# A change to a kernel

A Trainium2 kernel in raw Bass. Each change is traced through the code before it is run; then its result is given, and at the end why.

## The inputs

From the reference program:

~~~python
D_MODEL = 1024
BATCH = 1
SEQ = 256
DEPTH = 2
GRID_W = 64
CTX_LEN = 256
HEAD_DIM = 64
A_HEADS = 4
A_VDIM = 2 * HEAD_DIM
A_WIDTH = A_HEADS * A_VDIM
B_HEADS = 8
B_KV_HEADS = 2
B_REP = B_HEADS // B_KV_HEADS
B_WIDTH = B_HEADS * HEAD_DIM
A_Q_COLS = A_HEADS * 2 * HEAD_DIM
A_K_COLS = A_HEADS * 2 * HEAD_DIM
A_V_COLS = A_WIDTH
B_Q_COLS = B_HEADS * HEAD_DIM
B_K_COLS = B_KV_HEADS * HEAD_DIM
B_V_COLS = B_KV_HEADS * HEAD_DIM
IN_COLS = A_Q_COLS + A_K_COLS + A_V_COLS + B_Q_COLS + B_K_COLS + B_V_COLS
IN_SPLITS = (A_Q_COLS,
             A_Q_COLS + A_K_COLS,
             A_Q_COLS + A_K_COLS + A_V_COLS,
             A_Q_COLS + A_K_COLS + A_V_COLS + B_Q_COLS,
             A_Q_COLS + A_K_COLS + A_V_COLS + B_Q_COLS + B_K_COLS)
MIX_WIDTH = A_WIDTH + B_WIDTH
CONV_WIDTH = 3
MLP_HIDDEN = 4 * D_MODEL
ROPE_THETA = 10000.0
ROPE_FREQS = HEAD_DIM // 4
Q_BLOCK = 128
N_EVEN = (DEPTH + 1) // 2
N_ODD = DEPTH // 2
N_MOD = 6
EPS = 1e-6
DEPTH_2 = 1
def setup_inputs(seed=0):
    out = dict(first_inputs(seed))
    for name, value in second_inputs(seed + 1).items():
        if name != "x":
            out[name + "_2"] = value
    return out
def setup_inputs(seed=0):
    import zlib
    import numpy as np
    out = dict(_drawn_inputs(seed))
    spreads = {}
    factors = {'diff_lambda': 8.0,
     'diff_subln_g': 8.0,
     'q_norm_g': 8.0,
     'k_norm_g': 8.0,
     'conv_b': 8.0,
     'moba_q_gain_2': 5.832,
     'moba_k_gain_2': 4.59,
     'ffn_norm_g_2': 8.0,
     'peer_w_q_2': 3.982,
     'peer_sub_keys_2': 3.956,
     'peer_u_2': 4.364,
     'peer_v_2': 3.966}
    for name, (base, spread) in spreads.items():
        noise = np.random.default_rng([zlib.crc32(name.encode()), seed]).standard_normal(out[name].shape)
        drawn = base * np.exp(spread * noise) if base else spread * noise
        out[name] = __import__('jax').numpy.asarray(drawn.astype(out[name].dtype))
    for name, factor in factors.items():
        out[name] = (out[name] * factor).astype(out[name].dtype)
    return out
~~~

## The kernel

This version passes the check below. Parts that the changes do not touch are left out, as marked.

~~~python
from contextlib import ExitStack, contextmanager
import numpy as np
import concourse.bass as bass
from concourse import mybir
F32 = mybir.dt.float32
F32R = mybir.dt.float32r
U32 = mybir.dt.uint32
ALU = mybir.AluOpType
ACT = mybir.ActivationFunctionType
AX_X = mybir.AxisListType.X
P = 128
T = 256
D = 1024
KC = D // P
RING = 4
TRIP = 8
UNIT = 1024
ALPHA = 4.0 ** 0.25
LAM_INIT = 0.2
EPS = 1e-6
# ... lines 21 to 23 left out
TOPK = 16
# ... lines 25 to 29 left out
HOT_BANKS = 3
# ... lines 31 to 50 stand in the diff
FIRST_UNIT = {}
N_UNITS = 0
# ... lines 53 to 62 stand in the diff
SPLIT_IN_SLOT = [sum(IS_SPLIT[v] for v in range(_u % RING, _u + 1, RING)) for _u in range(N_UNITS)]
PARAM = {}
N_PARAM = 0
for _name, _n in (("c", 16), ("ada_b0", 48), ("ada_b1", 48), ("ln_g", 32), ("ln_b", 32), ("mix_g", 8),
                  ("ffn_g", 8), ("conv_w", 24), ("conv_b", 8), ("subln_g", 1), ("qn_g", 1), ("kn_g", 1),
                  ("mq_g", 1), ("mk_g", 1)):
    PARAM[_name] = N_PARAM
# ... lines 70 to 84 stand in the diff
FIRST_ORDER = (0, 4, 1, 5, 2, 6, 3, 7)
# ... lines 86 to 93 stand in the diff
    return 4 * min(GROUPS, -(-4 * (k + 1) // 5))
EARLY_BANKS = (4, 5, 0, 1)
A_MAPS = 2 * 4
MAPS = A_MAPS + 2 * 8
HEADS_AT = 15
# ... lines 99 to 102 left out
    def add(self, k=1):
        self.n += k
        return self.now()
    def now(self):
        return self.n if self.i is None else self.i * self.per + self.n
@contextmanager
def rolled(eng, trips, counts):
    was = {c: c.n for c, _ in counts}
    with eng.Fori(0, trips) as i:
# ... lines 112 to 114 left out
        for c, per in counts:
# ... lines 116 to 123 stand in the diff
            t = ctx.enter_context(nc.sbuf_tensor(name, shape, dt))
            at[name] = nc.sbuf_base - 4 * int(np.prod(shape[1:]))
            return t
        def rounded(name, like, shape, skip=0):
            return nc.alloc_sbuf_tensor_at(name, shape, F32R, offset=at[like] + 4 * skip)
        def sem(name):
            return ctx.enter_context(nc.semaphore(name))
# ... lines 131 to 133 left out
        late = sb("late", [P, 4096])
        resid = sb("resid", [P, 2, D])
        h = sb("h", [P, KC, T])
        par = sb("par", [P, N_PARAM])
# ... lines 138 to 144 stand in the diff
        ring_lo = rounded("ring_lo", "ring", [P, RING, UNIT])
# ... lines 146 to 153 left out
        def param(name, k=0, n=1):
            a = PARAM[name] + k
            return par[:, a:a + n]
        def const(name, n=P):
            return cst[:, CONST[name]:CONST[name] + n]
        def area(at, *shape):
            size = int(np.prod(shape))
            a = arena[:, at:at + size]
            if len(shape) == 2:
                a = a.rearrange("p (a b) -> p a b", b=shape[1])
            if len(shape) == 3:
                a = a.rearrange("p (a b c) -> p a b c", b=shape[1], c=shape[2])
            return a
        g_rows = [area(19456, 2, D), area(25600, 2, D)]
# ... lines 168 to 170 left out
        sq = area(23552, KC, T)
# ... lines 172 to 177 left out
        vare = area(29696, 2, 512)
# ... lines 179 to 213 left out
        QUARTER = 3 * N_EXP * T // 4
# ... lines 215 to 221 stand in the diff
        lamb = late[:, 3464:3720].rearrange("p (a n) -> p a n", a=4)
# ... lines 223 to 244 left out
        ps = ctx.enter_context(nc.psum_tensor("ps", [P, 8, 512], F32))
# ... lines 246 to 257 left out
        units_begun = sem("units_begun")
        full = [sem(f"full{b}") for b in range(8)]
        emptied = [sem(f"emptied{b}") for b in range(8)]
        params_in = sem("params_in")
# ... lines 262 to 269 stand in the diff
        h_act = sem("h_act")
        gate_rows_in = [sem(f"gate_rows_in{l}") for l in range(2)]
# ... lines 272 to 284 left out
        squared = sem("squared")
        var_ready = sem("var_ready")
        std_ready = sem("std_ready")
        centred = sem("centred")
        qk_ready = sem("qk_ready")
# ... lines 290 to 301 left out
        row_ready = sem("row_ready")
# ... lines 303 to 317 left out
        def unit_hi(act, u, i=None):
            s = u % RING
            act.wait_ge(landed[s], at_trip(i, 16 * TRIP // RING, 16 * (u // RING + 1)))
            act.activation(ring_hi[:, s, :], ring[:, s, :], ACT.Copy).then_inc(hi_ready, 1)
        def unit_lo(eng, u, i=None):
            s = u % RING
            eng.wait_ge(hi_ready, at_trip(i, TRIP, SPLIT_NO[u]))
            eng.tensor_tensor(ring_lo[:, s, :], ring[:, s, :], ring_hi[:, s, :],
                              ALU.subtract).then_inc(lo_ready[s], 1)
        block = ctx.enter_context(nc.Block())
        @block.tensor
        def _(pe):
            fills = [Count() for _ in range(8)]
            n_squared = Count()
            def start_fill(b):
                if fills[b].i is not None:
                    assert fills[b].n > 0
                if fills[b].n:
                    pe.wait_ge(emptied[b], fills[b].now())
# ... lines 337 to 340 left out
            def split_unit(u, i=None):
                pe.wait_ge(hi_ready, at_trip(i, TRIP, SPLIT_NO[u]))
                return ring_hi[:, u % RING, :], ring_lo[:, u % RING, :]
            def wait_unit_lo(u, i=None):
                pe.wait_ge(lo_ready[u % RING], at_trip(i, TRIP // RING, SPLIT_IN_SLOT[u]))
# ... lines 346 to 488 left out
            for g in range(EARLY_ADA // 4):
# ... lines 490 to 492 left out
                else:
# ... lines 494 to 537 stand in the diff
                one(6, const("rot_2d"), rope_s[t % 2].rearrange("p a b -> p (a b)")[:, 0:n], ps[:, 6, 0:n])
            def head_squares(t):
                pe.wait_ge(squared, n_squared.add())
# ... lines 541 to 561 left out
            def projections():
                for n, (t, half) in enumerate(PROJ_TILES):
# ... lines 564 to 567 left out
                    k_tile(PROJ_UNIT[n], lambda kc: hcat[:, kc, T if pair else 0:2 * T], 4 + t % 2, at=T * half,
                           done=tile_done(n) is not None)
                    if tile_done(n) is not None:
                        if t >= 1:
                            rotate(t - 1)
                        if 1 <= t <= 3:
# ... lines 574 to 581 stand in the diff
                    n = 13 + k4
                    w = unit(PROJ_UNIT[n])
                    for k2 in range(2):
                        kc = 2 * k4 + k2
                        for tt in range(4):
                            m = pe.matmul(ps[:, tt, :], hcat[:, kc, tt * P:(tt + 1) * P], w[:, k2 * 512:(k2 + 1) * 512],
                                          start=kc == 0, stop=kc == KC - 1)
                            if k2 == 0 and tt == 0:
                                m.then_inc(units_begun, 1)
                            elif kc == KC - 1:
# ... lines 592 to 599 stand in the diff
                start_fill(6)
                for tt in range(4):
                    for kc in range(KC):
                        m = pe.matmul(ps[:, 6, tt * P:(tt + 1) * P], hcat[:, kc, tt * P:(tt + 1) * P],
                                      w[:, kc * P:(kc + 1) * P], start=kc == 0, stop=kc == KC - 1)
                        if tt == 0 and kc == 0:
# ... lines 606 to 613 stand in the diff
                for k4 in range(4):
                    w_hi, w_lo = split_unit(u + k4)
# ... lines 616 to 632 left out
            def attention(n_maps, scores, keys_of, at_t, values, early=None, late_part=None):
                for m in range(n_maps + 2):
# ... lines 635 to 651 left out
                    if late_part is not None:
# ... lines 653 to 661 stand in the diff
# ... lines 662 to 678 left out
            def values_b(hd):
# ... lines 680 to 686 left out
# ... lines 687 to 692 stand in the diff
# ... lines 693 to 699 left out
            for m in range(MAPS + 3):
                if m < A_MAPS:
# ... lines 702 to 711 stand in the diff
                    pe.wait_ge(emptied[5], fills[5].now())
# ... lines 713 to 716 left out
                if 2 <= m < MAPS + 2:
# ... lines 718 to 720 left out
                    for kt in range(4):
                        t = pe.transpose(ps[:, b, kt * P:(kt + 1) * P], attn[:, m % 2, kt * P:(kt + 1) * P],
# ... lines 723 to 729 stand in the diff
# ... lines 730 to 732 left out
            def out_rows(stage, x_hi, x_lo, order, ready_at):
# ... lines 734 to 737 left out
# ... lines 738 to 745 stand in the diff
            out_rows("attn_out", mix_hi, mix_lo, MIX_ORDER, lambda kc: MIX_TILES_AT[kc])
            n_hid = Count()
            def mlp(l):
                u0 = FIRST_UNIT[f"mlp{l}"]
# ... lines 750 to 752 left out
                def down_up(j, i=None):
                    wait_hi, wait_lo = hid_waits()
                    rows_unit(u0 + 4 + 2 * j, hid_hi[:, j % 4, :], hid_lo[:, j % 4, :], wait_hi, wait_lo, i, first=j == 0)
# ... lines 756 to 777 left out
            h_tiles("conv_in", 8, h_hi_1)
            with rolled(pe, 2, [(fills[4], 4), (fills[5], 4)]) as i:
                for n in range(8, 16):
                    h_tile(FIRST_UNIT["conv_in"] + n, h_hi_1, 4 + n % 2, i)
# ... lines 782 to 950 left out
        def _(act):
            drains = {4: Count(), 5: Count()}
            steps = Count()
            act.dma_start(par[:, :], params).then_inc(params_in, 16)
            for dst, src in ((relb[0:32, :], rel_bias), (oneh[0:32, :], onehot), (dmask[0:8, :], dist_mask),
                             (lamb, lam_in), (cst[:, :], consts), (h[:, :, :], x_t), (z, ctx_t)):
                act.dma_start(dst, src).then_inc(inputs, 16)
# ... lines 958 to 965 stand in the diff
                act.wait_ge(full[b], drains[b].add())
                act.activation(dst, ps[:, b, 0:n], func, **kw).then_inc(emptied[b], 1)
            for g in range(EARLY_ADA // 4):
                act.wait_ge(full[EARLY_BANKS[g]], 1)
                act.activation(early_row[0:2, g, :], ps[0:2, EARLY_BANKS[g], :], ACT.Copy).then_inc(
# ... lines 971 to 974 left out
            def roots(n, k=1):
                for _ in range(k):
                    act.wait_ge(var_ready, n_var.add())
                    s = (n_var.n - 1) % 2
                    act.activation(vare[:, s, 0:n], vare[:, s, 0:n], ACT.Sqrt).then_inc(std_ready, 1)
            act.wait_ge(mod_cols, 1)
            for c, src in enumerate((h, z)):
                for kc in range(4, KC):
                    m = act.activation(hcat[:, kc, (1 - c) * T:(2 - c) * T], src[:, kc, :], ACT.Identity,
                                       scale=sc1p[:, kc, c:c + 1], bias=mod[0][:, SH1 + kc, c:c + 1])
# ... lines 985 to 1000 stand in the diff
                    drains[b].add()
                    if t <= 2:
                        act.wait_ge(full[b], drains[b].now())
                        act.activation(sq[:, 2 * t:2 * t + 2, :].rearrange("p a b -> p (a b)"), ps[:, b, :],
# ... lines 1005 to 1015 stand in the diff
# ... lines 1016 to 1030 left out
            def exp_b(m):
                c = m % 4
                act.activation(ps[:, c, :], ps[:, c, :], ACT.Exp, bias=nmax[:, c:c + 1], scale=SCALE,
                               accum_out=sums[:, c:c + 1]).then_inc(exp_ready, 1)
            def evac_ab(k, b):
                hd, qt = divmod(k, 2)
                act.activation(attn_t[:, hd % 2, :, qt * P:(qt + 1) * P],
                               ps[:, b, :].rearrange("p (a b) -> p a b", a=4), ACT.Copy).then_inc(emptied[b], 1)
            for m in range(MAPS + 2):
                if m < MAPS:
                    act.wait_ge(nmax_ready, n_nmax.add())
                    if m < A_MAPS:
# ... lines 1043 to 1054 stand in the diff
                    act.dma_start(bias, toeplitz).then_inc(bias_in, 16)
                    act.dma_start(resid[:, :, :], x_rows.rearrange("t p d -> p t d")).then_inc(x_rows_in, 16)
# ... lines 1057 to 1071 stand in the diff
            def deviation(tt):
# ... lines 1073 to 1142 left out
            def mlp(l):
                u0 = FIRST_UNIT[f"mlp{l}"]
                def hidden(j):
                    b = 4 + j % 2
                    act.wait_ge(full[b], drains[b].add())
                    act.activation(hid[:, j % 4, :], ps[:, b, 0:T], ACT.Relu).then_inc(emptied[b], 1)
# ... lines 1149 to 1154 stand in the diff
                with rolled(act, 7, [(drains[4], 2), (drains[5], 2)]) as i:
# ... lines 1156 to 1279 left out
        def _(dve):
            steps = Count()
            reads = {b: Count() for b in (0, 1, 2, 3, 6, 7)}
            def step(ins):
                ins.then_inc(dve_step, 1)
                steps.add()
            def settle():
                dve.wait_ge(dve_step, steps.now())
            def filled(b):
                dve.wait_ge(full[b], reads[b].add())
# ... lines 1290 to 1300 left out
            dve.wait_ge(act_step, 1)
# ... lines 1302 to 1309 stand in the diff
                                  par[:, bass.ds(PARAM[f"ada_b{l}"] + at, 4)].unsqueeze(2).broadcast_to([P, 4, 2]),
                                  ALU.add).then_inc(emptied[bank], 1)
            for g in range(EARLY_ADA // 4):
# ... lines 1313 to 1342 stand in the diff
            for c, src in enumerate((h, z)):
# ... lines 1344 to 1350 left out
            dve.tensor_tensor(rowbuf[0:8, :], rowbuf[0:8, :], dmask[0:8, :], ALU.add).then_inc(row_ready, 1)
            dve.wait_ge(row_ready, 1)
# ... lines 1353 to 1362 left out
            def variance(b, n=512):
                k = n_rstd.add()
                filled(b)
                dve.tensor_scalar(vare[:, (k - 1) % 2, 0:n], ps[:, b, 0:n], EPS, None, ALU.add).then_inc(var_ready, 1)
                dve.wait_ge(var_ready, k)
                dve.sem_inc(emptied[b], 1)
                return k
# ... lines 1370 to 1423 left out
            def scale_heads(t):
# ... lines 1425 to 1427 left out
# ... lines 1428 to 1433 stand in the diff
# ... lines 1434 to 1441 left out
                if n == 7:
                    inverse_root(heads, 24)
                    dve.sem_inc(rstd_ready, 1)
# ... lines 1445 to 1450 left out
# ... lines 1451 to 1462 stand in the diff
            dve.sem_inc(qk_ready, 1)
# ... lines 1464 to 1526 left out
            def norm_o(f):
# ... lines 1528 to 1533 left out
                dve.sem_inc(emptied[6], 1)
            for m in range(MAPS + 3):
                if m < A_MAPS:
# ... lines 1537 to 1545 stand in the diff
                if 1 <= m <= A_MAPS:
# ... lines 1547 to 1554 stand in the diff
# ... lines 1555 to 1557 left out
# ... lines 1558 to 1568 stand in the diff
# ... lines 1569 to 1686 left out
            def split_hidden(u0):
                def hidden(j):
                    dve.wait_ge(hid_ready, n_hid.add())
                    dve.tensor_copy(hid_hi[:, j % 4, :], hid2[:, j % 4, :]).then_inc(hid_hi_ready, 1)
                    dve.wait_ge(hid_hi_ready, n_hid.now())
                    dve.tensor_tensor(hid_lo[:, j % 4, :], hid2[:, j % 4, :], hid_hi[:, j % 4, :],
                                      ALU.subtract).then_inc(hid_lo_ready, 1)
# ... lines 1694 to 1699 stand in the diff
                        unit_lo(dve, u0 + 2 * j, i)
                hidden(31)
                unit_lo(dve, u0 + 62)
# ... lines 1703 to 1711 stand in the diff
# ... lines 1712 to 1716 left out
            for kc in range(KC):
# ... lines 1718 to 1740 left out
# ... lines 1741 to 1747 stand in the diff
# ... lines 1748 to 1883 left out
            step(dve.tensor_copy(iota16_ps, const("iota16", TOPK)))
# ... lines 1885 to 1949 left out
            dve.tensor_copy(iota_ps, const("iota")).then_inc(iota_ready, 1)
# ... lines 1951 to 2007 left out
        def _(pool):
            def units_lo(stage, trips, which=range(TRIP)):
                with pool.Fori(0, trips) as i:
# ... lines 2011 to 2019 stand in the diff
# ... lines 2020 to 2088 left out
        def _(sp):
# ... lines 2090 to 2093 left out
            with sp.Fori(1, N_UNITS // RING) as r:
                for s in range(RING):
                    sp.wait_ge(units_begun, r * RING + (s + 2 - RING))
                    load(r * RING + s, s)
            for v in range(N_UNITS // RING * RING, N_UNITS):
                sp.wait_ge(units_begun, v + 2 - RING)
# ... lines 2100 to 2103 left out
def _constants():
    c = np.zeros((P, N_CONST), np.float32)
# ... lines 2106 to 2112 stand in the diff
    def rotation(half):
        r = np.zeros((HEAD, HEAD))
        first = f % (2 * half) < half
        r[f[first], f[first] + half] = -1.0
        r[f[~first], f[~first] - half] = 1.0
# ... lines 2118 to 2124 stand in the diff
    t = np.arange(T)
# ... lines 2126 to 2129 left out
    put("cos_2d", np.tile(np.cos(ang), (2, 1)))
    put("sin_2d", np.tile(np.sin(ang), (2, 1)))
    half = HEAD // 2
    inv = np.float32(10000.0) ** (-np.arange(half, dtype=np.float32) / half)
    ang = (t[None].astype(np.float32) * inv[f % half][:, None]).astype(np.float32)
    put("cos_1d", np.tile(np.cos(ang), (2, 1)))
    put("sin_1d", np.tile(np.sin(ang), (2, 1)))
# ... lines 2137 to 2149 left out
    onehot = (np.arange(32)[:, None] == bucket[None]).astype(np.float32)
    mask = np.where(dist < 0, np.float32(MASKED), np.float32(0.0))
    return onehot, np.tile(mask, (8, 1)).astype(np.float32)
def _units(a):
    def tiles(w):
        return w.reshape(KC, P, -1, P).transpose(2, 1, 0, 3).reshape(-1, P, UNIT)
    def wide(w):
        return w.reshape(4, 2, P, -1, 512).transpose(3, 0, 2, 1, 4).reshape(-1, P, UNIT)
# ... lines 2158 to 2170 left out
    gate_b, gate_c, xv = np.split(a["conv_w_in"][0], 3, axis=1)
# ... lines 2172 to 2182 stand in the diff
        tiles(a["ret_w_branch_2"][0]),
        a["moba_w_branch_2"][0].reshape(4, P, 4, 2 * P).transpose(2, 1, 0, 3).reshape(-1, P, UNIT),
        rows(a["w_out_2"][0]), tiles(a["peer_w_q_2"][0]),
        keys.transpose(2, 0, 1).reshape(P, 2, UNIT).transpose(1, 0, 2),
# ... lines 2187 to 2192 stand in the diff
    twice = lambda v: np.tile(v.reshape(-1), 2).reshape(P, 1)
# ... lines 2194 to 2197 left out
    return np.ascontiguousarray(np.concatenate(parts, axis=1))
def kernel(**inputs):
# ... lines 2200 to 2203 left out
    stream = np.empty((N_UNITS, P, UNIT), np.float32)
    at = 0
# ... lines 2206 to 2211 left out
    onehot, dist_mask = _distances()
    arrays = {
        "stream": stream, "x_t": features(a["x"]), "x_rows": np.ascontiguousarray(a["x"].reshape(2, P, D)), "ctx_t": features(a["ctx"]), "params": _params(a),
# ... lines 2215 to 2228 stand in the diff
~~~

## The check

Each version is built for the chip and then run in the instruction-level simulator with its race detector on. The run must end, and the outputs must be finite and agree with the reference within bounds. A version can fail by a data race, a semaphore race, a deadlock, NaN or inf, wrong values, a read of memory that it has not written, or a refusal by the build. The simulator fills memory that was never written with NaN and refuses most reads of bytes that still belong to an earlier tile.

## Change 1, to the kernel above

~~~diff
--- before.py
+++ after.py
@@ -31,20 +31,22 @@
 GATED_UNITS = N_EXP - FIRST_GATED
 ADA_UNITS = 48
 EARLY_ADA = 16
-LATE_ADA = 2 * ADA_UNITS - EARLY_ADA
+ASIDE = 2 * ADA_UNITS - EARLY_ADA
 PROJ_TILES = [(0, 0), (0, 1), (1, 0), (1, 1), (2, 0), (3, 0), (3, 1), (4, 0), (4, 1), (5, 0), (6, 0), (7, 0), (8, 0)]
 N_PROJ = 18
-MID_ADA = 24
-def late_after(n):
-    return range(4 * n // 3, 4 * (n + 1) // 3)
+ASIDE_SLOTS = 4
+ASIDE_PER_PROJ = [1, 1, 1, 1, 3, 1, 1, 1, 1, 3, 3, 3, 3, 3, 3, 3, 3, 5]
+ASIDE_MAPS = 16
+ASIDE_AT_MAP = [*range(8), *range(9, 24, 2)]
+ASIDE_MLP = ASIDE - sum(ASIDE_PER_PROJ) - ASIDE_MAPS
+ASIDE_LEAD = 2
+def aside_after(n):
+    return range(sum(ASIDE_PER_PROJ[:n]), sum(ASIDE_PER_PROJ[:n + 1]))
 def tile_done(n):
     if n < len(PROJ_TILES) and (n + 1 == len(PROJ_TILES) or PROJ_TILES[n + 1][0] != PROJ_TILES[n][0]):
         return PROJ_TILES[n][0]
     return None
-FRONT = []
-for _n in range(N_PROJ):
-    FRONT += [(f"proj{_n}", 1), (f"ada_mid{_n}", len(late_after(_n)))]
-STAGES = [("ada0", EARLY_ADA), *FRONT, ("ada_late", LATE_ADA - MID_ADA), ("attn_out", 8), ("mlp0", 64),
+STAGES = [("ada0", EARLY_ADA), ("proj", N_PROJ), ("attn_out", 8), ("mlp0", 64),
           ("conv_in", 24), ("conv_out", 8), ("mlp1", 64), ("in2_qk", 16), ("in2_v", 12), ("in2_gates", 24),
           ("ret_out", 8), ("moba_out", 4), ("out2", 8), ("peer_q", 16), ("peer_keys", 2),
           ("peer_u", N_EXP), ("peer_v", N_EXP)]
@@ -53,10 +55,8 @@
 for _name, _n in STAGES:
     FIRST_UNIT[_name] = N_UNITS
     N_UNITS += _n
-LATE_UNIT = [FIRST_UNIT[f"ada_mid{_n}"] + _k for _n in range(N_PROJ) for _k in range(len(late_after(_n)))]
-LATE_UNIT += [FIRST_UNIT["ada_late"] + _k for _k in range(LATE_ADA - MID_ADA)]
-PROJ_UNIT = [FIRST_UNIT[f"proj{_n}"] for _n in range(N_PROJ)]
-SPLIT_STAGES = (*(f"ada_mid{_n}" for _n in range(N_PROJ)), "ada_late", "attn_out", "mlp0", "conv_in", "conv_out", "mlp1",
+PROJ_UNIT = [FIRST_UNIT["proj"] + _n for _n in range(N_PROJ)]
+SPLIT_STAGES = ("attn_out", "mlp0", "conv_in", "conv_out", "mlp1",
                 "in2_qk", "in2_v", "in2_gates", "out2", "peer_q", "peer_u", "peer_v")
 IS_SPLIT = [_name in SPLIT_STAGES for _name, _n in STAGES for _ in range(_n)]
 SPLIT_NO = np.cumsum(IS_SPLIT).tolist()
@@ -70,15 +70,16 @@
     N_PARAM += _n
 CONST = {}
 N_CONST = 0
-for _name, _n in (("ident", P), ("of_c", P), ("mean_64", P), ("mean_128", P), ("rot_2d", P), ("rot_1d", P),
-                  ("iota", P), ("iota16", TOPK), ("pair", 8), ("flip", P), ("cos_2d", T), ("sin_2d", T), ("cos_1d", T), ("sin_1d", T)):
+for _name, _n in (("ident", P), ("mean_64", P), ("mean_128", P), ("rot_2d", P), ("rot_1d", P),
+                  ("iota", P), ("iota16", TOPK), ("flip", P), ("cos_2d", T), ("sin_2d", T), ("cos_1d", T), ("sin_1d", T)):
     CONST[_name] = N_CONST
     N_CONST += _n
 DIST = 384
 DEC = 384
 SH1, SC1, G1, SH2, SC2, G2 = range(0, 48, 8)
-LATE_ROW_ORDER = [*range(12), 14, 15, 16, 17, 12, 13, 18, 19]
-LATE_ROWS = [divmod(EARLY_ADA + 4 * _r, ADA_UNITS) for _r in LATE_ROW_ORDER]
+ASIDE_ORDER = [(0, at + k) for at in (G1, SH2, SC2, G2) for k in range(8)]
+ASIDE_ORDER += [(1, at + k) for at in (SH1, SC1, G1, SH2, SC2, G2) for k in range(8)]
+GATE_AT = {7: (0, 0), 31: (0, 1)}
 MIX_ORDER = (4, 5, 0, 1, 6, 2, 3, 7)
 MIX_TILES_AT = {4: 1, 5: 2, 0: 3, 1: 3, 6: 4, 2: 5, 3: 5, 7: 6}
 TURN_ORDER = (0, 1, 4, 5, 2, 3, 6, 7)
@@ -86,8 +87,6 @@
 TURN_BANKS = (6, 7, 0, 1)
 ACT_TILES = 6
 GROUP = 4
-def is_gate_row(at):
-    return at // 8 * 8 in (G1, G2)
 def groups_before(k):
     return range(-(-4 * k // 5), min(GROUPS, -(-4 * (k + 1) // 5)))
 def tokens_gated(k):
@@ -116,8 +115,8 @@
             assert c.n - was[c] == per, (c.n, was[c], per)
     for c, per in counts:
         c.i, c.n = None, was[c] + per * trips
-def build(nc, stream, x_t, x_rows, ctx_t, params, consts, decay, lam_in, rel_bias, onehot, dist_mask, ada_rows, ln_rows,
-          bias_rows, out):
+def build(nc, stream, x_t, x_rows, ctx_t, params, consts, decay, lam_in, rel_bias, onehot, dist_mask, aside_w, c_row, ln_rows,
+          bias_rows, gate_cols, out):
     with ExitStack() as ctx:
         at = {}
         def sb(name, shape, dt=F32):
@@ -138,7 +137,6 @@
         cst = sb("cst", [P, N_CONST])
         mod = [sb(f"mod{l}", [P, 48, 2]) for l in range(2)]
         cact = sb("cact", [P, KC, 2])
-        cact4 = sb("cact4", [P, KC, 4], F32R)
         small = sb("small", [P, 160])
         gate_hi = sb("gate_hi", [P, T])
         gate_lo = sb("gate_lo", [P, T])
@@ -215,7 +213,8 @@
         sco = area(QUARTER, 2, 16, P)
         cand = area(QUARTER + 4096, 8, TOPK * TOPK)
         early_row = area(14336, EARLY_ADA // 4, 512)
-        mod_row = late[:, 2048:3072].rearrange("p (b n) -> p b n", b=2)
+        aside = [area(31744, UNIT), area(25600, UNIT), area(26624, UNIT), late[:, 2048:3072]]
+        c_all = area(28672, UNIT)
         bias = late[:, 0:2048].rearrange("p (h k) -> p h k", h=8)
         rowbuf = late[:, 3072:3072 + DIST]
         relb = late[:, 3456:3464]
@@ -262,8 +261,13 @@
         inputs = sem("inputs")
         bias_in = sem("bias_in")
         cact_ready = sem("cact_ready")
-        cact_hi = sem("cact_hi")
-        cact4_ready = sem("cact4_ready")
+        c_in = sem("c_in")
+        c_all_ready = sem("c_all_ready")
+        aside_in = [sem(f"aside_in{k}") for k in range(ASIDE_SLOTS)]
+        aside_product = sem("aside_product")
+        aside_done = sem("aside_done")
+        gate_column = sem("gate_column")
+        gate_out = sem("gate_out")
         sin_ready = sem("sin_ready")
         rstd_ready = sem("rstd_ready")
         h_dve = sem("h_dve")
@@ -494,44 +498,6 @@
                     early_columns(g - 1)
             early_columns(EARLY_ADA // 4 - 1)
             bias_row()
-            def ada_columns(row, with_heads=False):
-                pe.wait_ge(emptied[7], fills[7].now())
-                if is_gate_row(LATE_ROWS[row][1]):
-                    t = pe.matmul(ps[:, 7, :], const("of_c")[0:4, :], mod_row[0:4, 0, :], start=True, stop=True)
-                    t.then_inc(full[7], 1)
-                    fills[7].add()
-                    return
-                if with_heads:
-                    pe.wait_ge(squared, n_squared.add())
-                    for c in range(8):
-                        pe.matmul(ps[:, 7, 8 + c:9 + c], sq[:, c // 2, (c % 2) * P:(c % 2 + 1) * P],
-                                  const("mean_128", 1), start=True, stop=True)
-                for q in range(4):
-                    t = pe.matmul(ps[:, 7, 2 * q:2 * q + 2], mod_row[0:4, 0, q * P:(q + 1) * P],
-                                  const("pair", 2)[0:4, :], start=True, stop=True)
-                t.then_inc(full[7], 1)
-                fills[7].add()
-            def late_unit(k, columns=True):
-                if k % 4 == 0:
-                    if k and columns:
-                        ada_columns(k // 4 - 1)
-                    start_fill(7)
-                w_hi, w_lo = split_unit(LATE_UNIT[k])
-                for w in (w_hi, w_lo):
-                    if w is w_lo:
-                        wait_unit_lo(LATE_UNIT[k])
-                    for k2 in range(2):
-                        kc = 2 * (k % 4) + k2
-                        t = pe.matmul(ps[0:4, 7, :], cact4[:, kc, :], w[:, k2 * 512:(k2 + 1) * 512],
-                                      start=w is w_hi and kc == 0, stop=w is w_lo and kc == KC - 1)
-                        if w is w_hi and k2 == 0:
-                            t.then_inc(units_begun, 1)
-                if k % 4 == 3:
-                    t.then_inc(full[7], 1)
-                    fills[7].add()
-            def ada_pair(q, columns=False):
-                late_unit(MID_ADA + 2 * q, columns)
-                late_unit(MID_ADA + 2 * q + 1)
             def rotate(t):
                 n = 512 if t in (0, 1, 3, 4) else T
                 pe.wait_ge(sin_ready, t + 1)
@@ -574,8 +540,6 @@
                             head_squares(t - 1)
                         if 4 <= t <= 6:
                             spread_roots(t - 4)
-                    for k in late_after(n):
-                        late_unit(k)
                 for tt in range(4):
                     start_fill(tt)
                 for k4 in range(4):
@@ -592,8 +556,6 @@
                                 m.then_inc(full[tt], 1)
                     if k4 == 0:
                         rotate(8)
-                    for k in late_after(n):
-                        late_unit(k)
                 for tt in range(4):
                     fills[tt].add()
                 w = unit(PROJ_UNIT[17])
@@ -606,8 +568,6 @@
                             m.then_inc(units_begun, 1)
                 m.then_inc(full[6], 1)
                 fills[6].add()
-                for k in late_after(17):
-                    late_unit(k)
             def h_v_units(u, h_hi):
                 for tt in range(2):
                     start_fill(tt)
@@ -653,9 +613,7 @@
                         late_part(m)
             pe.wait_ge(h_dve, 1)
             pe.wait_ge(h_act, 1)
-            pe.wait_ge(cact4_ready, 1)
             projections()
-            ada_pair(0, True)
             pe.wait_ge(qk_ready, n_qk.add())
             def scores_a(m):
                 hd, qt = divmod(m, 2)
@@ -687,6 +645,14 @@
                 if g == 1:
                     m.then_inc(full[b], 1)
                     fills[b].add()
+            def head_o_squares():
+                pe.wait_ge(squared, n_squared.add())
+                start_fill(7)
+                for c in range(8):
+                    m = pe.matmul(ps[:, 7, c:c + 1], sq[:, c // 2, (c % 2) * P:(c % 2 + 1) * P], const("mean_128", 1),
+                                  start=True, stop=True)
+                m.then_inc(full[7], 1)
+                fills[7].add()
             def spread_o_roots(f):
                 if f == 0:
                     pe.wait_ge(rstd_ready, 2)
@@ -702,10 +668,8 @@
                     scores_a(m)
                 elif m < MAPS:
                     scores_b(m - A_MAPS)
-                k = MID_ADA + 2 * (m + 1)
-                if k % 4 == 0:
-                    ada_columns(k // 4 - 1, m == HEADS_AT)
-                late_unit(k, False)
+                if m == HEADS_AT:
+                    head_o_squares()
                 if m >= 4 and m % 2 == 0:
                     hd = m // 2 - 2
                     pe.wait_ge(emptied[4], fills[4].now())
@@ -723,7 +687,6 @@
                                          const("ident"))
                     t.then_inc(full[b], 1)
                     fills[b].add()
-                late_unit(k + 1, False)
                 if m in SPREAD_AT:
                     spread_o_roots(SPREAD_AT.index(m))
             def out_tiles(stage, src, mark_name):
@@ -738,8 +701,6 @@
                 for n in range(KC - GROUP):
                     kc = order[n]
                     rows_unit(FIRST_UNIT[stage] + n, x_hi[:, kc, :], x_lo[:, kc, :], ready(kc), lambda: None, first=n == 0)
-                    if stage == "attn_out" and n == 0:
-                        ada_columns(LATE_ADA // 4 - 1)
                 last = order[KC - GROUP:]
                 rows_group(FIRST_UNIT[stage] + KC - GROUP, [x_hi[:, kc, :] for kc in last], [x_lo[:, kc, :] for kc in last],
                            [ready(kc) for kc in last], [lambda: None] * GROUP)
@@ -958,8 +919,9 @@
             act.wait_ge(params_in, 16)
             act.activation(cact[:, :, :], param("c", 0, 16).rearrange("p (k c) -> p k c", c=2),
                            ACT.Silu).then_inc(cact_ready, 1)
-            act.wait_ge(cact_ready, 1)
-            act.activation(cact4[:, :, 0:2], cact[:, :, :], ACT.Copy).then_inc(cact_hi, 1)
+            act.dma_start(c_all, bass.AP(c_row.tensor, c_row.offset, [[0, P], [1, D]])).then_inc(c_in, 16)
+            act.wait_ge(c_in, 16)
+            act.activation(c_all, c_all, ACT.Silu).then_inc(c_all_ready, 1)
             act.wait_ge(lam_sum, 1)
             act.activation(lam2, lam2, ACT.Exp).then_inc(act_step, 1)
             def drain(b, dst, func=ACT.Copy, n=T, **kw):
@@ -985,16 +947,29 @@
                 m.then_inc(h_act, 1)
             def on_all(rows, k):
                 return bass.AP(rows.tensor, rows.offset + k * D, [[0, P], [1, D]])
-            def gate_rows(l):
-                for k in range(2):
-                    act.dma_start(g_rows[l][:, k, :], on_all(ada_rows, 2 * l + k)).then_inc(gate_rows_in[l], 16)
+            def aside_load(k):
+                s = k % ASIDE_SLOTS
+                if k >= ASIDE_SLOTS:
+                    act.wait_ge(aside_done, k - ASIDE_SLOTS + 1)
+                act.dma_start(aside[s], aside_w[k]).then_inc(aside_in[s], 16)
+            def gate_column_out(l, k):
+                n = 2 * l + k
+                act.wait_ge(gate_column, n + 1)
+                at = G2 if k else G1
+                act.dma_start(bass.AP(gate_cols.tensor, gate_cols.offset + n * D, [[1, P], [P, KC]]),
+                              mod[l][:, at:at + KC, 0], allow_slow_non_contiguous=True).then_inc(gate_out, 16)
+            def gate_row_in(l, k):
+                n = 2 * l + k
+                act.wait_ge(gate_out, 16 * (n + 1))
+                act.dma_start(g_rows[l][:, k, :], on_all(gate_cols, n)).then_inc(gate_rows_in[l], 16)
             def norm_rows(r):
                 for k in range(2):
                     act.dma_start(ln_at[r % 2][:, k, :], on_all(ln_rows, 2 * r + k)).then_inc(ln_rows_in[r], 16)
-            gate_rows(0)
+            for k in range(ASIDE_SLOTS - 1):
+                aside_load(k)
+            act.wait_ge(row_ready, 1)
+            aside_load(ASIDE_SLOTS - 1)
             for n in range(N_PROJ):
-                for k in late_after(n):
-                    unit_hi(act, LATE_UNIT[k])
                 t = tile_done(n)
                 if t is not None:
                     b = 4 + t % 2
@@ -1005,11 +980,14 @@
                                        ACT.Square).then_inc(squared, 1)
                 if t == 3:
                     roots(24)
-                    act.wait_ge(row_ready, 1)
                     act.dma_start(bias_rows, rowbuf[0:8, :]).then_inc(row_out, 16)
-            gate_rows(1)
-            for k in range(MID_ADA, MID_ADA + 4):
-                unit_hi(act, LATE_UNIT[k])
+                for k in aside_after(n):
+                    aside_load(k + ASIDE_SLOTS)
+                if n == 7:
+                    gate_column_out(0, 0)
+                if n == 9:
+                    gate_row_in(0, 0)
+            gate_column_out(0, 1)
             n_nmax = Count()
             def attention(n_maps, exp_of, evac_of, between=None):
                 for m in range(n_maps + 1):
@@ -1043,12 +1021,22 @@
                         exp_a(m)
                     else:
                         exp_b(m - A_MAPS)
-                k = MID_ADA + 2 * (m + 2)
-                unit_hi(act, LATE_UNIT[k])
+                if m == 2:
+                    gate_row_in(0, 1)
                 if m >= 2:
                     act.wait_ge(full[4 + m % 2], drains[4 + m % 2].add())
                     evac_ab(m - 2, 4 + m % 2)
-                unit_hi(act, LATE_UNIT[k + 1])
+                if m in ASIDE_AT_MAP:
+                    q = ASIDE_AT_MAP.index(m)
+                    k = sum(ASIDE_PER_PROJ) + q
+                    act.wait_ge(aside_product, q + 1)
+                    l, at_col = ASIDE_ORDER[k]
+                    act.activation(aside[k % ASIDE_SLOTS], aside[k % ASIDE_SLOTS], ACT.Copy,
+                                   accum_out=mod[l][:, at_col, 0:1]).then_inc(aside_done, 1)
+                    if q + ASIDE_SLOTS < ASIDE_MAPS:
+                        aside_load(k + ASIDE_SLOTS)
+                if m >= MAPS:
+                    unit_hi(act, FIRST_UNIT["attn_out"] + m - MAPS)
                 if m == A_MAPS:
                     act.wait_ge(row_out, 16)
                     toeplitz = bass.AP(bias_rows.tensor, bias_rows.offset, [[1, P], [DIST, 8], [1, T]])
@@ -1057,15 +1045,12 @@
                     act.wait_ge(h_dve, 2)
                     act.wait_ge(h_act, 2)
                     norm_rows(0)
-                if m == MAPS:
-                    act.wait_ge(qk_ready, 1)
-                    norm_rows(1)
                 if m == HEADS_AT - 2:
                     act.wait_ge(o_ready, 1)
                     act.activation(sq[:, 0:4, :], o_a, ACT.Square).then_inc(squared, 1)
                 if m == HEADS_AT:
                     roots(8)
-            for n in range(KC):
+            for n in range(2, KC):
                 unit_hi(act, FIRST_UNIT["attn_out"] + n)
             n_centred = Count()
             n_norm, n_stat, n_scale, n_square = Count(), Count(), Count(), Count()
@@ -1149,6 +1134,25 @@
                     act.wait_ge(emptied[b], drains[b].now())
                     act.activation(hid2[:, j % 4, :], hid[:, j % 4, :], ACT.Square).then_inc(hid_ready, 1)
                 unit_hi(act, u0 + 2)
+                if l == 0:
+                    first = ASIDE - ASIDE_MLP
+                    for j in range(31):
+                        hidden(j)
+                        for n in ((3 + j,) if j < 3 else (2 * j, 2 * j + 1)):
+                            unit_hi(act, u0 + n)
+                        if j < ASIDE_MLP:
+                            aside_load(first + j)
+                        if j == ASIDE_MLP + ASIDE_LEAD + 1:
+                            for k in range(2):
+                                gate_column_out(1, k)
+                            norm_rows(1)
+                        if j == ASIDE_MLP + ASIDE_LEAD + 3:
+                            for k in range(2):
+                                gate_row_in(1, k)
+                    hidden(31)
+                    unit_hi(act, u0 + 62)
+                    unit_hi(act, u0 + 63)
+                    return
                 for j in range(3):
                     hidden(j)
                     unit_hi(act, u0 + 3 + j)
@@ -1302,8 +1306,6 @@
             step(dve.tensor_tensor(nlam, lam2[:, 1:2], lam2[:, 0:1], ALU.subtract))
             settle()
             step(dve.tensor_scalar(nlam, nlam, -LAM_INIT, None, ALU.add))
-            dve.wait_ge(cact_hi, 1)
-            dve.tensor_tensor(cact4[:, :, 2:4], cact[:, :, :], cact4[:, :, 0:2], ALU.subtract).then_inc(cact4_ready, 1)
             def mod_columns(l, bank, at):
                 filled(bank)
                 dve.tensor_tensor(mod[l][:, bass.ds(at, 4), :], ps[:, bank, 0:8].rearrange("p (a b) -> p a b", b=2),
@@ -1313,30 +1315,16 @@
                 mod_columns(0, 6 + g % 2, 4 * g)
             reads[0].add()
             reads[1].add()
-            def late_columns(row, with_heads=False):
-                l, at = LATE_ROWS[row]
-                if is_gate_row(at):
-                    if at % 8 == 0:
-                        dve.wait_ge(gate_rows_in[l], 32)
-                    half = at % 8 // 4
-                    dst = g_rows[l][:, int(at >= G2), half * 512:(half + 1) * 512]
-                    filled(7)
-                    dve.tensor_tensor(dst, ps[:, 7, :], dst, ALU.add).then_inc(emptied[7], 1)
-                    return
-                if not with_heads:
-                    mod_columns(l, 7, at)
-                    return
-                filled(7)
-                step(dve.tensor_tensor(mod[l][:, at:at + 4, :], ps[:, 7, 0:8].rearrange("p (a b) -> p a b", b=2),
-                                       param(f"ada_b{l}", at, 4).unsqueeze(2).broadcast_to([P, 4, 2]), ALU.add))
-                k = n_rstd.add()
-                dve.tensor_scalar(vare[:, (k - 1) % 2, 0:8], ps[:, 7, 8:16], EPS, None, ALU.add).then_inc(var_ready, 1)
-                settle()
-                dve.wait_ge(var_ready, k)
-                dve.sem_inc(emptied[7], 1)
-            def late_row():
-                filled(7)
-                dve.tensor_copy(mod_row[0:4, 0, :], ps[0:4, 7, :]).then_inc(emptied[7], 1)
+            def aside_column(k):
+                s = k % ASIDE_SLOTS
+                l, at_col = ASIDE_ORDER[k]
+                dve.wait_ge(aside_in[s], 16 * (k // ASIDE_SLOTS + 1))
+                dve.scalar_tensor_tensor(out=aside[s], in0=aside[s], scalar=1.0, in1=c_all, op0=ALU.mult, op1=ALU.mult,
+                                         accum_out=mod[l][:, at_col, 0:1]).then_inc(aside_done, 1)
+            def add_bias(l, at_col, n, done):
+                dve.wait_ge(aside_done, done)
+                m = mod[l][:, at_col:at_col + n, 0]
+                return dve.tensor_tensor(m, m, param(f"ada_b{l}", at_col, n), ALU.add)
             dve.wait_ge(emptied[7], reads[7].now())
             dve.tensor_scalar(sc1p, mod[0][:, SC1:SC1 + 8, :], 1.0, None, ALU.add).then_inc(mod_cols, 1)
             dve.wait_ge(mod_cols, 1)
@@ -1428,6 +1416,7 @@
                 dst = zk[:, 4, :].rearrange("p (a b) -> p a b", a=2) if t == 2 else roped(t)
                 dve.tensor_tensor(dst, ps[:, b, :].rearrange("p (a b) -> p a b", a=2), dst,
                                   ALU.mult).then_inc(emptied[b], 1)
+            dve.wait_ge(c_all_ready, 1)
             for n in range(N_PROJ):
                 t = tile_done(n)
                 if t is not None:
@@ -1451,12 +1440,10 @@
                 if n == 17:
                     filled(6)
                     dve.tensor_copy(bv.rearrange("p a b -> p (a b)"), ps[:, 6, :]).then_inc(emptied[6], 1)
-                for k in late_after(n):
-                    if k and k % 4 == 0:
-                        late_columns(k // 4 - 1)
-                    if k % 4 == 3:
-                        late_row()
-            late_columns(MID_ADA // 4 - 1)
+                for k in aside_after(n):
+                    aside_column(k)
+                    if k in GATE_AT:
+                        add_bias(0, G2 if GATE_AT[k][1] else G1, KC, k + 1).then_inc(gate_column, 1)
             for b in (0, 1, 3):
                 dve.wait_ge(emptied[b], reads[b].n)
             dve.wait_ge(emptied[6], reads[6].n)
@@ -1537,9 +1524,8 @@
                     max_a(m)
                 elif m < MAPS:
                     max_b(m - A_MAPS)
-                k = MID_ADA + 2 * (m + 1)
-                if k % 4 == 0:
-                    late_columns(k // 4 - 1, m == HEADS_AT)
+                if m == HEADS_AT:
+                    variance(7, 8)
                 if m == HEADS_AT + 2:
                     inverse_root(n_rstd.n, 8)
                     dve.sem_inc(rstd_ready, 1)
@@ -1547,8 +1533,6 @@
                     norm_a(m - 1)
                 elif A_MAPS < m <= MAPS:
                     norm_b(m - 1 - A_MAPS)
-                if k % 4 == 2 and k + 1 < LATE_ADA - 1:
-                    unit_lo(dve, LATE_UNIT[k + 1])
                 if m >= 4 and m % 2 == 0:
                     hd = m // 2 - 2
                     if hd < 4:
@@ -1558,11 +1542,8 @@
                     if hd == 3:
                         dve.wait_ge(emptied[6], reads[6].n)
                         dve.sem_inc(o_ready, 1)
-                if k % 4 == 2:
-                    late_row()
                 if m in SPREAD_AT:
                     norm_o(SPREAD_AT.index(m))
-            late_columns(LATE_ADA // 4 - 1)
             def wait_branch(name):
                 dve.wait_ge(emptied[4], mark[name][0])
                 dve.wait_ge(emptied[5], mark[name][1])
@@ -1694,6 +1675,21 @@
                 for j in range(3):
                     unit_lo(dve, u0 + 2 + j)
                     hidden(j)
+                    if u0 == FIRST_UNIT["mlp0"] and j >= ASIDE_LEAD:
+                        aside_column(ASIDE - ASIDE_MLP + j - ASIDE_LEAD)
+                if u0 == FIRST_UNIT["mlp0"]:
+                    for j in range(3, 31):
+                        hidden(j)
+                        unit_lo(dve, u0 + 2 * j)
+                        if j - ASIDE_LEAD < ASIDE_MLP:
+                            aside_column(ASIDE - ASIDE_MLP + j - ASIDE_LEAD)
+                        if j - ASIDE_LEAD == ASIDE_MLP:
+                            for at_col in (G1, G2):
+                                add_bias(1, at_col, KC, ASIDE).then_inc(gate_column, 1)
+                    hidden(31)
+                    unit_lo(dve, u0 + 62)
+                    unit_lo(dve, u0 + 63)
+                    return
                 with rolled(dve, 7, [(n_hid, 4)]) as i:
                     for j in range(3, 7):
                         hidden(j)
@@ -1703,9 +1699,14 @@
                 unit_lo(dve, u0 + 63)
             unit_lo(dve, FIRST_UNIT["attn_out"] + KC - 1)
             dve.wait_ge(x_rows_in, 16)
+            step(add_bias(0, SH2, 2 * KC, 24))
+            settle()
             fold(0, 0, SC2, SH2)
+            dve.wait_ge(gate_rows_in[0], 32)
             layer_norm(g_rows[0][:, 0, :])
             split_hidden(FIRST_UNIT["mlp0"])
+            step(add_bias(1, SH1, 2 * KC, 48))
+            settle()
             fold(1, 1, SC1, SH1)
             dve.wait_ge(resid_done, 1)
             layer_norm(g_rows[0][:, 1, :])
@@ -1741,7 +1742,10 @@
                 settle()
                 split_tile(y_ps, conv_hi[:, kc, :], conv_lo[:, kc, :])
             unit_lo(dve, FIRST_UNIT["conv_out"] + KC - 1)
+            step(add_bias(1, SH2, 2 * KC, 72))
+            settle()
             fold(2, 1, SC2, SH2)
+            dve.wait_ge(gate_rows_in[1], 32)
             dve.wait_ge(resid_done, 2)
             layer_norm(g_rows[1][:, 0, :])
             split_hidden(FIRST_UNIT["mlp1"])
@@ -2011,9 +2015,11 @@
                     for n in which:
                         unit_lo(pool, FIRST_UNIT[stage] + n, i)
             odd = range(1, TRIP, 2)
-            for k in range(LATE_ADA):
-                if k < MID_ADA or k % 4 != 3 or k == LATE_ADA - 1:
-                    unit_lo(pool, LATE_UNIT[k])
+            pool.wait_ge(c_all_ready, 1)
+            for k in range(sum(ASIDE_PER_PROJ), sum(ASIDE_PER_PROJ) + ASIDE_MAPS):
+                a = aside[k % ASIDE_SLOTS]
+                pool.wait_ge(aside_in[k % ASIDE_SLOTS], 16 * (k // ASIDE_SLOTS + 1))
+                pool.tensor_tensor(a, a, c_all, ALU.mult).then_inc(aside_product, 1)
             n_pool = Count()
             def residual(r):
                 after = mark["rows", r]
@@ -2106,7 +2112,6 @@
     def put(name, a):
         c[:, CONST[name]:CONST[name] + a.shape[1]] = a
     put("ident", np.eye(P))
-    put("of_c", np.concatenate([np.tile([[1.0], [0.0]], (2, P)), np.zeros((P - 4, P))]))
     put("mean_64", np.kron(np.eye(2), np.full((HEAD, HEAD), 1.0 / HEAD)))
     put("mean_128", np.full((P, P), 1.0 / P))
     f = np.arange(HEAD)
@@ -2118,7 +2123,6 @@
         return np.kron(np.eye(2), r).T
     put("rot_2d", rotation(HEAD // 4))
     put("rot_1d", rotation(HEAD // 2))
-    put("pair", np.concatenate([np.tile(np.eye(2), (2, 1)), np.zeros((P - 4, 2))]))
     put("flip", np.eye(P)[::-1])
     put("iota", np.tile(np.arange(P), (P, 1)))
     put("iota16", np.tile(np.arange(TOPK), (P, 1)))
@@ -2172,11 +2176,8 @@
     keys = a["peer_sub_keys_2"][0].reshape(16, N_EXP, P)
     u = a["peer_u_2"][0].reshape(N_EXP, N_EXP, KC, P)
     proj = np.concatenate([tiles(bq), tiles(bk), tiles(aq), tiles(ak), wide(v), tiles(bvw)])
-    ada = np.concatenate([wide(a["ada_w"][0]), wide(a["ada_w"][1])])
-    late = ada[EARLY_ADA:].reshape(-1, 4, P, UNIT)[LATE_ROW_ORDER].reshape(-1, P, UNIT)
-    front = [part for n in range(N_PROJ) for part in (proj[n:n + 1], late[late_after(n).start:late_after(n).stop])]
     return [
-        ada[:EARLY_ADA], *front, late[MID_ADA:],
+        wide(a["ada_w"][0])[:EARLY_ADA], proj,
         rows(np.concatenate([wo[:512], wo_b]))[list(MIX_ORDER)], *mlp(a["mlp_w1"][0], a["mlp_w2"][0]),
         np.stack([tiles(gate_c), tiles(xv), tiles(gate_b)], axis=1).reshape(-1, P, UNIT), rows(a["conv_w_out"][0]), *mlp(a["mlp_w1"][1], a["mlp_w2"][1]),
         tiles(rq), tiles(rk), tiles(mq), tiles(mk), wide(rvw), wide(mvw), tiles(rg), tiles(ga), tiles(gb),
@@ -2187,6 +2188,9 @@
         u.transpose(1, 3, 2, 0).reshape(N_EXP, P, UNIT),
         a["peer_v_2"][0].reshape(N_EXP, N_EXP, UNIT).transpose(1, 0, 2),
     ]
+def _aside(a):
+    columns = [w.T.reshape(ADA_UNITS, P, D) for w in a["ada_w"]]
+    return np.ascontiguousarray(np.stack([columns[l][at] for l, at in ASIDE_ORDER]))
 def _params(a):
     def cols(v):
         return np.ascontiguousarray(v).reshape(-1, P).T
@@ -2215,14 +2219,15 @@
         "consts": _constants(), "decay": _decay(),
         "lam_in": np.ascontiguousarray(np.broadcast_to(a["diff_lambda"], (P, 4, HEAD))),
         "rel_bias": np.ascontiguousarray(a["rel_bias_2"]), "onehot": onehot, "dist_mask": dist_mask,
-        "ada_rows": np.ascontiguousarray(a["ada_b"].reshape(2, 6, D)[:, [2, 5]].reshape(4, D)),
+        "aside_w": _aside(a), "c_row": np.ascontiguousarray(a["c"][0].reshape(D)),
         "ln_rows": np.ascontiguousarray(np.stack([a["ln_g"].reshape(4, D), a["ln_b"].reshape(4, D)], axis=1).reshape(8, D)),
     }
     nc = bacc.Bacc("TRN2", target_bir_lowering=False, num_devices=1)
     args = [nc.dram_tensor(n, v.shape, F32, kind="ExternalInput").ap() for n, v in arrays.items()]
     bias_rows = nc.dram_tensor("bias_rows", (8, DIST), F32).ap()
+    gate_cols = nc.dram_tensor("gate_cols", (4, D), F32).ap()
     out = nc.dram_tensor("out", (2, P, D), F32, kind="ExternalOutput").ap()
-    build(nc, *args, bias_rows, out)
+    build(nc, *args, bias_rows, gate_cols, out)
     r = run_bass_kernel_spmd(nc, [arrays], core_ids=[0])
     y = r.results[0]["out"]
     return np.ascontiguousarray(y).reshape(1, T, D)
~~~

### Trace

1. Hunks in order.
- Constants: the late stages become `ASIDE*`, and the stream loses 80 units.
- `CONST` loses `of_c` and `pair`; `LATE_ROW_ORDER` becomes `ASIDE_ORDER` and `GATE_AT`.
- Buffers: `cact4` goes. `aside` takes arena 31744, 25600 and 26624 plus `late[2048:3072]`; `c_all` takes arena 28672.
- Semaphores: `c_in`, `c_all_ready`, `aside_in[4]`, `aside_product`, `aside_done`, `gate_column` and `gate_out` are new.
- PE: the late units and columns go; `head_o_squares` uses bank 7.
- ACT: `c_all` load and Silu, aside loads, gate DMAs through DRAM `gate_cols`, accumulating copies in the maps, mlp0 unrolled, `norm_rows(1)` moved.
- DVE: `aside_column`, `add_bias`, `variance(7, 8)`, mlp0 unrolled, new gate waits.
- Pool: sixteen products.
- Host: `_aside`, `c_row`, `gate_cols`.

2. Do the counts cover all columns? `ASIDE` = 96-16 = 80. `ASIDE_PER_PROJ` sums to 4+3+4+24+5 = 40, the maps take 16 and the mlp takes 24. `ASIDE_ORDER` has 32+48 = 80 entries. The early 16 units give 4 groups of 512 columns, which is SH1 and SC1, so G1 comes next. Order indices for layer 0: G1 0..7, SH2 8..15, SC2 16..23, G2 24..31. For layer 1: SH1 32..39, SC1 40..47, G1 48..55, SH2 56..63, SC2 64..71, G2 72..79. The done counts 8, 32, 24, 48, 72 and 80 in `add_bias` match these.

3. Stream. `attn_out` now starts at 34, where it was 114; both are 2 mod 4, so slots stay. ACT takes attn_out units 0 and 1 at m=24 and 25, then `range(2, KC)`. Load 35 needs `units_begun` 33, and PE reaches 34 by projection's end. No cycle arises there.

4. Aside loads in the projections. Loads 0..2 go out, then 3 after `row_ready`, then `aside_load(k + 4)` waits `aside_done` >= k+1. First: load 4 waits for 1. Middle: n=9, k=11..13, loads 15..17 wait for 12..14. Last: k=39, load 43 waits for 40. DVE column k needs load k, issued four columns earlier; column 39 needs load 39, issued at k=35 after done 36. DVE reaches n=7 with column 9, loaded at ACT n=4, so `roots(24)` at n=6 does not starve it. The slot wait `16 * (k // 4 + 1)` has one DMA per slot in flight. These close.

5. Can ACT's increments of `aside_done` mix with DVE's? Load 43 waits for 40, so all forty DVE increments of the projections have landed before ACT's first map increment. Pool k=40 waits `aside_in[0]` >= 176, and loads 0,4,...,40 are eleven, giving 176. ACT at m=0 waits `aside_product` 1, then load 44 waits done 41, its own copy. At m=23, q=15 and done becomes 56. `ASIDE_AT_MAP` has 8+8 = 16 entries.

6. mlp0. ACT at j issues load 56+j, waiting for done 53+j; DVE at j runs column 54+j. At j=4 load 60 waits 57, which is column 56 at DVE j=2. At j=23 load 79 waits 76, column 75 at DVE j=21. DVE finishes column 79 at j=25, and at j=26 adds the G1 and G2 biases. ACT j=27 asks `gate_column` 3 and 4, which DVE j=26 gives with no need of ACT j=28. The hi units are 3..5, then 6..61, then 62 and 63; DVE's lo units are the same even set as seven trips of four. Whether the old path did more after its loop is in left-out lines.

7. Memory. Slots 1 and 2 are `g_rows[1]`, 25600..27648. The row loads into it come at j=29, after `gate_column` 4, which follows `aside_done` 80, so the slots are free. `c_all`, 28672..29696, sits below `vare` and above the slots. `norm_rows(1)` also now comes after the last column. Some other users of 31744 and 28672 are left out.

8. Operands. The DVE instruction has two SBUF inputs, both starting at partition 0. Pool's product is SBUF only. ACT's Copy with `accum_out` has the form of `exp_b`. `_aside` transposes to `[48, P, D]`, so partition p holds the weights of output column p; the free sum is the wanted dot product. `add_bias` waits on `aside_done`, as the Trainium skill's VectorE page asks of same-engine read after write. Whether `fold` reads column 1 of `mod` is in left-out lines.

9. Bank 7 in the maps. PE at m=15 waits `squared` from ACT m=13, calls `start_fill(7)` and writes eight columns; DVE's `variance(7, 8)` waits `filled(7)` and ACT's `roots(8)` follows at m=15. One fill, one read, one `emptied` increment: balanced.

10. `gate_out`: one semaphore for four output DMAs. `gate_column_out(0, 0)` at n=7 brings 16, and `gate_row_in(0, 0)` at n=9 waits 16 before the next output is issued. `gate_column_out(0, 1)` then brings 32, awaited at m=2. Both have one DMA in flight.

11. Does layer 1 keep that? At j=27 `for k in range(2): gate_column_out(1, k)` issues outputs n=2 and n=3 back to back. Between them ACT waits only `gate_column` 4, which is DVE's and says nothing of output 2. At j=29 `gate_row_in(1, 0)` runs `act.wait_ge(gate_out, 16 * (n + 1))` = 48 with both outputs possibly in flight. From 32, the sixteen increments that reach 48 may be, say, 12 of output 2 and 4 of output 3. The Trainium skill's DMA page says this directly: two DMAs in flight sharing one semaphore can satisfy the earlier threshold before the earlier DMA has landed, and completion is not FIFO per issuing engine. The two hidden steps between are no wait on either DMA. `gate_row_in(1, 0)` would then read `gate_cols` row 2 unordered with its write. The wait of 64 for row 3 is the full total and is sound.

12. Remaining gate waits. `gate_rows_in[l]` is awaited at 32, the total of its two loads, before `layer_norm(g_rows[l][:, 0, :])`. That closes.

13. Weighing: the fault is the wait of 48 on `gate_out`, met by increments of either of two unordered DMAs. The DRAM read of row 2 is its consequence, so the semaphore race comes first. No deadlock or wrong index appears in the printed lines. The main doubt is whether the detector treats two DMAs of one queue as unordered, along with the unseen overlaps. The forecast is a semaphore race.

Verdict before the run: it fails with a semaphore race (chance of passing: 30 in 100).

### Result

The version failed with a semaphore race.

~~~text
SemaphoreRace: Activation (I-9427) waits for semaphore $139 gate_out >= 48, which can be met by Activation (I-9405) (incremented it to 48) and also by Activation (I-9407) (incremented it to 64): on hardware the wait may pass after either.
~~~

## Trying a fix

Step 11 found this: I-9405 and I-9407 are the output DMAs n=2 and n=3, either of which can meet I-9427's wait for `gate_out` >= 48. Layer 1's row loads must wait for the full total, 64; layer 0 keeps one output in flight.

~~~diff
--- before.py
+++ after.py
@@ -961,5 +961,5 @@
             def gate_row_in(l, k):
                 n = 2 * l + k
-                act.wait_ge(gate_out, 16 * (n + 1))
+                act.wait_ge(gate_out, 16 * (n + 1 if l == 0 else 4))
                 act.dma_start(g_rows[l][:, k, :], on_all(gate_cols, n)).then_inc(gate_rows_in[l], 16)
             def norm_rows(r):
~~~

The count of 64 needs all sixteen increments of each of the four outputs, so neither layer 1 output can stand in for the other, and both rows have landed before either is read. Both outputs are issued at j=27, before the waits at j=29, so no new cycle arises. The remaining risk is a second fault hidden by the first, such as an overlap of `ln_at[1]` or `c_all` in left-out lines. A pass is more likely than not. Chance of passing: 75 in 100.

The patched version passed the check.

The run confirms that 64, the total of the four outputs, removes the race and brings no deadlock; the patched version was not run on a chip. The patch cures the fault. The load of row 2 now also waits for output n=3, which it does not read. The full total is one cure and not the only one: a wait for 48 before output n=3 is issued would also order the two outputs. Whether `ln_at[1]` and `c_all` overlap rests on left-out lines, and the run showed no fault there.

## Why change 1 failed

The rule is on the Trainium skill's DMA page: the engines of a DMA finish independently, and completion is not FIFO per issuing engine, so a count below the full total of DMAs in flight names none of them. Before the change no such wait was needed: `gate_rows` loaded the bias rows from the input `ada_rows`, and DVE added the products to them in SBUF, with no write to DRAM. On a chip the load of `gate_cols` row 2 might run before that row has landed.

The trace in hindsight. The forecast was right, and by the real cause. Step 11 decided it, and step 10 rightly cleared layer 0. Recounted: 40 + 16 + 24 = 80 columns, the last at DVE j=25, outputs at ACT j=27, row loads at j=29. The result settles the doubt in step 13 for this case: the checker does treat the increments that these two DMAs of one queue make on `gate_out` as unordered. Steps 6, 7 and 8 left the rest of the old mlp path, other users of the arena areas and the reads of `fold` to left-out lines; the pass of the patched version shows no fault there in the simulator.

To carry over. When a change makes several DMAs increment one semaphore, find every wait below the full total and check that each DMA it does not count is ordered after that wait, or after the increments that the wait counts, above all where calls safe one at a time are put in a loop.
